# A change to a kernel

A Trainium2 kernel in raw Bass. Each change is traced through the code before it is run; then its result is given, and at the end why.

## The inputs

From the reference program:

~~~python
D_MODEL = 1024
BATCH = 1
SEQ = 1024
DEPTH = 1
DEC_BATCH = 8
DEC_SEQ = 4
PAST_LEN = 512
PAGE_SIZE = 128
MIX_WIDTH = D_MODEL
GDN_WIDTH = MIX_WIDTH // 2
GDN_HEADS = 4
GDN_DK = GDN_WIDTH // GDN_HEADS
GDN_DV = GDN_WIDTH // GDN_HEADS
GDN_CONV = 4
GDN_CHUNK = 64
DIFF_WIDTH = MIX_WIDTH - GDN_WIDTH
DIFF_HEADS = 4
DIFF_DV = DIFF_WIDTH // DIFF_HEADS
DIFF_DQK = DIFF_DV // 2
Q_BLOCK = 128
D_FF = 2816
FFN_CONV = 3
EPS = 1e-6
COL_GDN_Z = 3 * GDN_WIDTH
COL_GDN_B = 4 * GDN_WIDTH
COL_GDN_A = COL_GDN_B + GDN_HEADS
COL_DIFF = COL_GDN_A + GDN_HEADS
IN_COLS = COL_DIFF + 3 * DIFF_WIDTH
kernel_name = 'hybrid_gdn_diffattn_step'
~~~

The reference program's inputs, by name, type and shape:

~~~text
x_prompt: float32 [1, 1024, 1024]
x_sample: float32 [8, 4, 1024]
state_gdn_conv: float32 [1, 8, 3, 1536]
state_gdn_S: float32 [1, 8, 4, 128, 128]
cache_k: float32 [1, 40, 128, 4, 128]
cache_v: float32 [1, 40, 128, 4, 128]
page_table: int32 [8, 4]
state_ffn_conv: float32 [1, 8, 2, 5632]
attn_norm_g: float32 [1, 1024]
w_in: float32 [1, 1024, 3592]
gdn_conv_w: float32 [1, 4, 1536]
gdn_A_log: float32 [1, 4]
gdn_dt_bias: float32 [1, 4]
gdn_out_norm_g: float32 [1, 128]
diff_q_norm_g: float32 [1, 64]
diff_k_norm_g: float32 [1, 64]
diff_lambda_q1: float32 [1, 64]
diff_lambda_k1: float32 [1, 64]
diff_lambda_q2: float32 [1, 64]
diff_lambda_k2: float32 [1, 64]
diff_subln_g: float32 [1, 128]
w_out: float32 [1, 1024, 1024]
ffn_norm_g: float32 [1, 1024]
w_up: float32 [1, 1024, 5632]
ffn_conv_w: float32 [1, 3, 5632]
ffn_conv_b: float32 [1, 5632]
w_down: float32 [1, 2816, 1024]
~~~

## The kernel

This version passes the check below. Parts that the changes do not touch are left out, as marked.

~~~python
import math
from contextlib import ExitStack
import concourse.bass as bass
from concourse import mybir
F32 = mybir.dt.float32
F32R = mybir.dt.float32r
BF16 = mybir.dt.bfloat16
I32 = mybir.dt.int32
ALU = mybir.AluOpType
ACT = mybir.ActivationFunctionType
AX = mybir.AxisListType
P = 128
D = 1024
KT = D // P
SEQ = 1024
NB = 8
NL = 4
NS = NB * NL
T = SEQ + NS
NG = 3
TG = T // NG
H = 4
DH = 128
HALF = 64
# ... lines 25 to 31 left out
PAGE = 128
NPG = 4
# ... lines 34 to 37 left out
NLEV = 7
NT = SEQ // P
# ... lines 40 to 49 left out
def levels_done(turn, level, levels=NLEV):
# ... lines 51 to 53 left out
def over(ap, axis, shape):
    return ap.unsqueeze(axis).to_broadcast(shape)
def samples(buf, start, pad, lo, n):
    return buf[:, start:start + NB * (pad + NL)].rearrange("p (b c) -> p b c", b=NB)[:, :, lo:lo + n]
class Memory:
# ... lines 59 to 66 left out
        return self.nc.alloc_sbuf_tensor_at(name, shape, dt, offset=offset)
    def sb(self, name, shape, dt=F32):
        return self.at(name, shape, dt, self.take(math.prod(shape[1:]) * (2 if dt == BF16 else 4)))
    def ps(self, name, shape, dt=F32):
        return self.held.enter_context(self.nc.psum_tensor(name, shape, dt))
    def free(self):
        self.held.close()
def hybrid_step(nc, i, o):
    held = []
    def sem(name):
        held.append(nc.alloc_semaphore(name=name))
        return held[-1]
    def phase(step, *args):
        step(nc, *args, sem)
        nc.clear_and_free_semaphores(held)
        nc.all_engine_barrier()
# ... lines 83 to 88 stand in the diff
        "ones": keep.sb("ones", [P, P]),
        "cols": keep.sb("cols", [P, 2 * KT]),
# ... lines 91 to 93 left out
        "pages": keep.sb("pages", [1, NB * NPG], I32),
# ... lines 95 to 98 left out
    feat = keep.at("feat", [P, 5 * H, T], F32, feat_at)
    ba = keep.sb("ba", [P, NT + 1, 2 * H])
# ... lines 101 to 103 left out
    c["free"] = x_split.top
    phase(norm_and_projection, i, o, c, feat, ba, x_hi, x_lo, x_scratch, z_scratch)
    c["free"] = keep.top
# ... lines 107 to 113 stand in the diff
    o_hi = o_split.at("o_hi", [P, KT, T], F32R, o_at)
    o_lo = o_split.at("o_lo", [P, KT, T], F32R, o_at + 4 * KT * T)
    c["free"] = o_split.top
    phase(output_and_mlp, i, o, c, feat, o_hi, o_lo, o_at, feat_at, x_scratch)
# ... lines 118 to 125 left out
def norm_and_projection(nc, i, o, c, feat, ba, x_hi, x_lo, x_scratch, z_scratch, sem):
# ... lines 127 to 144 left out
    rows = m.at("rows", [20, P], F32, scale_at)
# ... lines 146 to 223 left out
    assert [u for u in uses if u[0] == "job"] == [("job", j) for j in range(NJ)]
    assert [u for u in uses if u[0] == "rows"] == [("rows", p) for p in range(NPIECE)]
# ... lines 226 to 248 left out
    with nc.Block() as block:
# ... lines 250 to 499 left out
                nc.vector.tensor_scalar(diag[t % 2][0:n, 0:n], c["ident"][0:n, 0:n], rstd[0:n, t:t + 1], None, ALU.mult
                                        ).then_inc(diag_made, 1)
# ... lines 502 to 638 left out
        def _(pe):
# ... lines 640 to 667 left out
            nc.tensor.transpose(psum[0][:, 0, 0:20], rows[:, :], c["ident"][0:20, 0:20]).then_inc(rows_turned, 1)
# ... lines 669 to 705 left out
            def gates(g):
# ... lines 707 to 750 left out
                    mm = nc.tensor.transpose(small[0:n, bank("rows", p), h * P:(h + 1) * P], src, c["ident"][:, :])
# ... lines 752 to 771 left out
def chunk_masks(nc, m, sem, n, name):
# ... lines 773 to 775 left out
    def emit(pool):
# ... lines 777 to 782 left out
        for t, fill in ((up, 0.0), (far, NEG)):
# ... lines 784 to 787 left out
            if blocks > 1:
                pool.wait_ge(ready, k)
                pool.affine_select(out=v, in_=v, compare_op=ALU.is_ge, fill=fill, base=0,
                                   pattern=[[-width, blocks], [0, width]], channel_multiplier=1).then_inc(ready, 1)
# ... lines 792 to 803 stand in the diff
        k += 1
        pool.wait_ge(made, k)
        pool.affine_select(out=v, in_=v, compare_op=ALU.is_ge, fill=0.0, base=0 if turned else -b,
                           pattern=[[-2 * b, n // (2 * b)], [0, b]], channel_multiplier=1).then_inc(made, 1)
        k += 1
        pool.wait_ge(made, k)
        pool.affine_select(out=v, in_=v, compare_op=ALU.is_ge, fill=0.0, base=(b if turned else 2 * b) - 1,
                           pattern=[[2 * b, n // (2 * b)], [0, b]], channel_multiplier=-1).then_inc(made, 1)
        k += 1
    return k
def load_page(queue, i, c, name, b, j):
# ... lines 815 to 833 stand in the diff
    side = m.ps("c_side", [P, 512])
# ... lines 835 to 843 left out
    made, made2 = sem("a_made"), sem("a_masks")
    v_in = [sem(f"a_v_in{s}") for s in range(2)]
# ... lines 846 to 866 stand in the diff
    group_end, count = [], 0
    for _, qb in units:
# ... lines 869 to 874 stand in the diff
        b = 1 << level
        return ap.rearrange("p h (a c) -> p (h a) c", c=2 * b)[:, :, odd * b:(odd + 1) * b]
    def toks(n):
        return slice(n * P, (n + 1) * P)
    def groups_of(a):
        return (units[a][1] + 4) // 4
    def group_size(a, g):
        return min(4, units[a][1] + 1 - 4 * g)
    def groups_until(a, g):
        return group_end[a] - groups_of(a) + g
    def beta(n):
# ... lines 886 to 901 stand in the diff
            sp.wait_ge(S_out, 16)
            sp.wait_ge(v_in[0], 32)
            sp.wait_ge(v_in[1], 32)
        @block.gpsimd
        def _(pool):
            def rows(n):
                if n >= 1:
                    pool.wait_ge(R_done, n)
# ... lines 910 to 937 stand in the diff
            pool.memset(ident16[:, :], 0.0).then_inc(made, 1)
            pool.memset(far16[:, :], 0.0).then_inc(made, 1)
            pool.wait_ge(made, 2)
            pool.affine_select(out=ident16[:, :], in_=ident16[:, :], compare_op=ALU.not_equal, fill=1.0, base=0,
# ... lines 942 to 979 stand in the diff
                mm.then_inc(KK_done, 1)
            def spread_beta(n):
                pe.wait_ge(rows_b, n + 1)
                pe.wait_ge(KE_ready, n + 1)
# ... lines 984 to 989 stand in the diff
            def turn_keys(n):
                pe.wait_ge(PT_ready, n + 1)
                for h in range(H):
# ... lines 993 to 1041 stand in the diff
                    pe.wait_ge(S_done, n)
                for h in range(H):
                    mm = nc.tensor.matmul(side[:, h * P:(h + 1) * P], wT[:, h, :], S[n % 2][:, h, :], start=True, stop=True)
                mm.then_inc(wS_done, 1)
            def state_next(n):
                pe.wait_ge(vn_ready, n + 1)
                for h in range(H):
                    mm = nc.tensor.matmul(side[:, h * P:(h + 1) * P], kdec[n % 2][:, h, :], vn[:, h, :], start=True, stop=True)
                mm.then_inc(S_product, 1)
            def state_out(n):
# ... lines 1052 to 1058 left out
            def scores(a):
# ... lines 1060 to 1073 left out
            def turn_map(a, g):
# ... lines 1075 to 1082 left out
                    mm = nc.tensor.transpose(turned_ps[:, j, :], e[a % NE][0][:, b * P:(b + 1) * P], c["ident"][:, :])
                mm.then_inc(turned, 1)
            def multiply(a):
                h, qb = units[a]
                pe.wait_ge(block_kept, group_end[a])
                pe.wait_ge(v_in[h % 2], 16 * (h // 2 + 1))
                for b in range(qb + 1):
                    mm = nc.tensor.matmul(out_ps, v[h % 2][:, b, :], mapT[:, b, :], start=(b == 0), stop=(b == qb))
                mm.then_inc(multiplied, 1)
            pe.wait_ge(ranks_made, 2)
# ... lines 1093 to 1154 stand in the diff
            def keep_gcum(n):
                act.wait_ge(C_done, n + 1)
                nc.scalar.copy(gcum[:, :], chain[1][:, 0:H]).then_inc(gcum_kept, 1)
                act.wait_ge(gcum_kept, n + 1)
                if n >= 1:
                    act.wait_ge(beg_ready, n)
# ... lines 1161 to 1167 stand in the diff
                act.wait_ge(maxed, 2 * a + x + 1)
                nc.scalar.activation(e[a % NE][x][:, 0:n], score[x][:, 0:n], ACT.Exp, bias=nmax[:, a % NE, x:x + 1],
                                     scale=1.0, accum_out=total[:, a % NE, x:x + 1]).then_inc(expd, 1)
            def keep_map(a, g):
                if g == 0 and a >= 1:
                    act.wait_ge(multiplied, a)
                act.wait_ge(turned, groups_until(a, g) + 1)
                k = group_size(a, g)
                nc.scalar.copy(mapT[:, 4 * g:4 * g + k, :], turned_ps[:, 0:k, :]).then_inc(block_kept, 1)
            def keep_out(a):
# ... lines 1178 to 1185 stand in the diff
                nc.scalar.copy(u[:, :, :], heads(chain[0][:, :])).then_inc(u_kept, 1)
            def keep_w(n):
                act.wait_ge(w_done, n + 1)
                nc.scalar.copy(wT[:, :, :], heads(chain[1][:, :])).then_inc(w_kept, 1)
            def keep_o(n):
                act.wait_ge(o_done, n + 1)
# ... lines 1192 to 1227 stand in the diff
                if n == 0:
                    dve.wait_ge(ranks_made, 2)
                dve.wait_ge(R_done, n + 1)
                dve.wait_ge(gcum_kept, n + 1)
                if n >= 1:
                    dve.wait_ge(kdec_ready, n)
                for h in range(H):
                    ins = nc.vector.scalar_tensor_tensor(out=ET[:, h, :], in0=side[:, h * P:(h + 1) * P], scalar=gcum[:, h:h + 1],
                                                         in1=far[:, :], op0=ALU.subtract, op1=ALU.add)
                ins.then_inc(arg_ready, 1)
            def keys_decayed(n):
# ... lines 1239 to 1245 stand in the diff
                dve.wait_ge(B_done, n + 1)
                nc.vector.tensor_tensor(AT[n % 2][:, :, :], heads(side[:, :]), AT[n % 2][:, :, :], ALU.mult).then_inc(AT_ready, 1)
            def queries_decayed(n):
                dve.wait_ge(KQ_done, n + 1)
                nc.vector.tensor_tensor(PT[n % 2][:, :, :], heads(side[:, :]), ET[:, :, :], ALU.mult).then_inc(PT_ready, 1)
            def keys_by_token(n):
                dve.wait_ge(kt_done, n + 1)
                dve.wait_ge(beg_ready, n + 1)
                nc.vector.tensor_tensor(kbg[n % 2][:, :, :], heads(side[:, :]), over(beg[:, :], 2, W4), ALU.mult).then_inc(kbg_ready, 1)
                nc.vector.tensor_tensor(kdec[n % 2][:, :, :], heads(side[:, :]), ET[:, :, P - 1:P].to_broadcast(W4), ALU.mult
                                        ).then_inc(kdec_ready, 1)
# ... lines 1257 to 1286 stand in the diff
                    dve.wait_ge(o_done, n)
                nc.vector.tensor_tensor(vn[:, :, :], u[:, :, :], heads(side[:, :]), ALU.subtract).then_inc(vn_ready, 1)
            def next_state(n):
                dve.wait_ge(S_product, n + 1)
                dve.wait_ge(decayed, n + 1)
                nc.vector.tensor_tensor(S[(n + 1) % 2][:, :, :], heads(side[:, :]), S_dec[:, :, :], ALU.add).then_inc(S_done, 1)
            def maxima(a):
                n = (units[a][1] + 1) * P
                dve.wait_ge(scored, 2 * a + 2)
                for x in range(2):
                    nc.vector.tensor_reduce(out=nmax[:, a % NE, x:x + 1], in_=score[x][:, 0:n], axis=AX.X, op=ALU.max,
                                            negate=True).then_inc(maxed, 1)
            def difference(a):
# ... lines 1300 to 1307 left out
                dve.wait_ge(weighted, a + 1)
# ... lines 1309 to 1347 stand in the diff
def sample_stage(nc, i, o, c, feat, ba, key_in, z_scratch, sem):
    m = Memory(nc, c["free"], c["limit"])
    LEV = 2
    R, C = [NS, H, NS], [NS, H, DH]
    row_g, row_b, ET, AT, PT, D, DT, M = (m.sb(f"s_{n}", R) for n in ("row_g", "row_b", "ET", "AT", "PT", "D", "DT", "M"))
    kbg, kdec, vb, vn = (m.sb(f"s_{n}", C) for n in ("kbg", "kdec", "vb", "vn"))
    e_row = m.sb("s_e_row", [P, H, NS])
# ... lines 1355 to 1362 left out
    NBT = 2
# ... lines 1364 to 1383 left out
    mask = m.sb("p_mask", [P, NBT, NS])
# ... lines 1385 to 1404 left out
    state_in, state_out = sem("s_state_in"), sem("s_state_out")
    own_made, mask_made, rows_ready, pe_done = (sem(f"s_{n}") for n in ("own_made", "mask_made", "rows_ready", "pe_done"))
    act_done, dve_done, wq_put, identity_put, decayed = (
        sem(f"s_{n}") for n in ("act_done", "dve_done", "wq_put", "identity_put", "decayed"))
    PE = {n: k + 1 for k, n in enumerate("gcum row beta KK KQ k_turned v_turned M0 D0 M1 D1 u w wqS vn_turned o "
                                         "S0 S1 S2 S3 S4 S5 S6 S7".split())}
# ... lines 1411 to 1415 left out
    v_in = [sem(f"p_v_in{b}") for b in range(NB)]
    made, setup_ps, setup_sb, q_put = sem("p_made"), sem("p_setup_ps"), sem("p_setup_sb"), sem("p_q_put")
    key_turned, key_kept = ([sem(f"p_{n}{x}") for x in range(2)] for n in ("key_turned", "key_kept"))
    scored, fresh_scored, masked, max_parts, maxed, expd, summed, inverse, weight, weighted, map_turned, map_kept, multiplied, out_kept, out_turned, out_added = (
# ... lines 1420 to 1425 left out
    def cols(ap, at, rows=NS):
# ... lines 1427 to 1450 left out
    with nc.Block() as block:
# ... lines 1452 to 1466 left out
        def _(pool):
# ... lines 1468 to 1470 left out
            nc.gpsimd.tensor_tensor(row_b[:, :, :], over(c["ident"][0:NS, 0:NS], 1, R), over(b_gate, 2, R), ALU.mult
                                    ).then_inc(rows_ready, 1)
# ... lines 1473 to 1487 left out
                nc.gpsimd.tensor_copy(t[:, :, :], over(c["ident"][0:NS, 0:NS], 1, R)).then_inc(identity_put, 1)
# ... lines 1489 to 1499 left out
            rows = sign_row[:, :].rearrange("p (a x l) -> p a x l", x=2, l=NL)
# ... lines 1501 to 1529 left out
            for h in range(H):
                mine = state[:, :, :].rearrange("p (b h) v -> p b h v", h=H)[:, :, h, :]
                last = e_row[:, h, :].rearrange("p (b l) -> p b l", b=NB)[:, :, NL - 1:NL]
# ... lines 1533 to 1565 left out
                    mm = nc.tensor.transpose(bank_b[0:NS, h * DH:(h + 1) * DH], (v if x else k)[:, h, :], c["ident"][:, :])
# ... lines 1567 to 1606 left out
                    mm = nc.tensor.transpose(bank_b[0:NS, h * DH:(h + 1) * DH], vnT[:, h, :], c["ident"][:, :])
# ... lines 1608 to 1623 left out
                    nc.tensor.transpose(fresh_ps[1][:, t * NS:(t + 1) * NS], maskT[:, t, :], c["ident"][0:NS, 0:NS])
# ... lines 1625 to 1663 left out
            def turn_map(t):
                pe.wait_ge(weighted, t + 1)
                for j in range(NPG):
                    nc.tensor.transpose(score[t][:, j * P:(j + 1) * P], e[t][:, j * PAGE:(j + 1) * PAGE], c["ident"][:, :])
                nc.tensor.transpose(fresh_ps[t][0:NS, 0:P], e[t][:, PAST:PAST + NS], c["ident"][:, :]).then_inc(map_turned, 1)
# ... lines 1669 to 1682 left out
                    mm = nc.tensor.transpose(fresh_ps[t][:, h * P:(h + 1) * P], out_rows[t][:, h * DH:(h + 1) * DH], c["ident"][:, :])
# ... lines 1684 to 1798 left out
            def exps(t):
                act.wait_ge(maxed, t + 1)
                nc.scalar.activation(e[t][:, 0:PAST], score[t][:, :], ACT.Exp, bias=stat[t][:, 2:3], scale=1.0,
                                     accum_out=stat[t][:, 3:4])
                nc.scalar.activation(e[t][:, PAST:PAST + NS], fresh[t][:, :], ACT.Exp, bias=stat[t][:, 2:3], scale=1.0,
                                     accum_out=stat[t][:, 4:5]).then_inc(expd, 1)
            def keep_out(t):
                act.wait_ge(multiplied, t + 1)
                nc.scalar.copy(out_rows[t], score[t][:, :]).then_inc(out_kept, 1)
# ... lines 1808 to 1994 left out
                nc.vector.tensor_copy(spread_r[:, x * SET:(x + 1) * SET, :], over(c["ident"][:, x:P:NS], 2, [P, SET, P])
                                      ).then_inc(spread_made, 1)
# ... lines 1997 to 2062 left out
def output_and_mlp(nc, i, o, c, feat, o_hi, o_lo, o_at, feat_at, x_scratch, sem):
# ... lines 2064 to 2069 left out
    NRW = NB * F_PAD + CF + 1
    Q = 11
    col = m.sb("f_col", [P, 2 * FT, NRW])
    rstd = m.sb("h_rstd", [P, T])
    rows = m.sb("f_rows", [NRW, Q * P])
# ... lines 2075 to 2432 left out
                    mm = nc.tensor.transpose(down[q][:, j * NRW:(j + 1) * NRW], rows[:, j * P:(j + 1) * P], c["ident"][0:NRW, 0:NRW])
# ... lines 2434 to 2507 left out
                    mm = nc.tensor.transpose(up[2 + q % 2][0:F_TAIL, j * P:(j + 1) * P], tail[:, 4 * q + j, :], c["ident"][:, :])
# ... lines 2509 to 2517 left out
                        mm = nc.tensor.transpose(up[2 + half][:, (n % 4) * P:(n % 4 + 1) * P], hT[:, t, n * P:(n + 1) * P], c["ident"][:, :])
# ... lines 2519 to 2542 left out
                    mm = nc.tensor.transpose(up[2 + half][0:NS, (t % 4) * P:(t % 4 + 1) * P], hT[:, t, SEQ:T], c["ident"][:, :])
# ... lines 2544 to 2569 left out
~~~

## The check

Each version is built for the chip and then run in the instruction-level simulator with its race detector on. The run must end, and the outputs must be finite and agree with the reference within bounds. A version can fail by a data race, a semaphore race, a deadlock, NaN or inf, wrong values, a read of memory that it has not written, or a refusal by the build. The simulator fills memory that was never written with NaN and refuses most reads of bytes that still belong to an earlier tile.

## Change 1, to the kernel above

~~~diff
--- before.py
+++ after.py
@@ -83,6 +83,8 @@
         held.clear()
     x_scratch = nc.dram_tensor("x_scratch", (P, KT, T), F32, kind="Internal").ap()
     z_scratch = nc.dram_tensor("z_scratch", (P, H, T), F32, kind="Internal").ap()
+    at_scratch = nc.dram_tensor("at_scratch", (2, H, P + 1, P), F32, kind="Internal").ap()
+    dd_scratch = nc.dram_tensor("dd_scratch", (2, 2, H, P + 1, P), F32, kind="Internal").ap()
     keep = Memory(nc)
     c = {
         "ident": keep.sb("ident", [P, P]),
@@ -107,7 +109,7 @@
     NK = 3
     c["limit"] = keep.limit - NK * 4 * NPG * GW
     key_in = [keep.at(f"p_key{s}", [P, NPG, GW], F32, c["limit"] + s * 4 * NPG * GW) for s in range(NK)]
-    phase(delta_and_attention, i, o, c, feat, ba, key_in)
+    phase(delta_and_attention, i, o, c, feat, ba, key_in, at_scratch, dd_scratch)
     phase(sample_stage, i, o, c, feat, ba, key_in, z_scratch)
     o_split = Memory(nc, keep.top)
     o_at = o_split.take(4 * 2 * KT * T)
@@ -792,12 +794,12 @@
                 k += 1
         return k
     return up, far, ready, emit
-def level_masks(pool, mask, levels, n, made, turned=False):
+def level_masks(pool, mask, levels, n, made, turned=False, first=0):
     pool.memset(mask, 0.0).then_inc(made, 1)
     pool.wait_ge(made, 1)
     k = 1
     for level in range(levels):
-        b = 1 << level
+        b = 1 << (first + level)
         v = mask[:, level, :].rearrange("p (a c) -> p a c", c=2 * b)[:, :, b:2 * b] if turned else \
             mask[:, level, :].rearrange("p (a c) -> p a c", c=2 * b)[:, :, 0:b]
         pool.memset(v, 1.0).then_inc(made, 1)
@@ -815,19 +817,28 @@
     cache = i[name][0].rearrange("n p h d -> n p (h d)")
     page = queue.value_load(c["pages"][0:1, b * NPG + j:b * NPG + j + 1], min_val=0, max_val=i[name].shape[1] - 1)
     return cache[bass.ds(page, 1)].rearrange("o (p c) w -> (o p) c w", c=NPG)
-def delta_and_attention(nc, i, o, c, feat, ba, key_in, sem):
+def delta_and_attention(nc, i, o, c, feat, ba, key_in, at_scratch, dd_scratch, sem):
     m = Memory(nc, c["free"], c["limit"])
     W4 = [P, H, P]
     NE = 2
+    SB16 = 16
+    NBLK = P // SB16
+    NLV = 3
+    LV0 = NLEV - NLV
     def pair_of(name, shape):
         return [m.sb(f"{name}{s}", shape) for s in range(2)]
-    e_row, AT, PT, kbg, kdec, vb, qg = (pair_of(n, W4) for n in ("c_e_row", "c_AT", "c_PT", "c_kbg", "c_kdec", "c_vb", "c_qg"))
+    AT, PT, kbg, kdec, vb, qg = (pair_of(n, W4) for n in ("c_AT", "c_PT", "c_kbg", "c_kdec", "c_vb", "c_qg"))
+    e_row = [m.sb(f"c_e_row{s}", W4) for s in range(3)]
     AT_off = pair_of("c_AT_off", W4)
-    row_g, row_b, ET, D, DT, M, u, wT, vn, S_dec = (
-        m.sb(f"c_{n}", W4) for n in ("row_g", "row_b", "ET", "D", "DT", "M", "u", "wT", "vn", "S_dec"))
+    row_g, row_b, ET, M, u, wT, vn, S_dec = (
+        m.sb(f"c_{n}", W4) for n in ("row_g", "row_b", "ET", "M", "u", "wT", "vn", "S_dec"))
+    DD = [m.sb(f"c_DD{s}", [P, 2 * H, P]) for s in range(2)]
+    blk = m.sb("c_blk", [H * NBLK, SB16, SB16])
+    blk_X = m.sb("c_blk_X", [H * NBLK, 2, SB16, SB16])
+    blk_t = m.sb("c_blk_t", [H * NBLK, SB16 * SB16 // 2])
     gcum, eg, beg = (m.sb(f"c_{n}", [P, H]) for n in ("gcum", "eg", "beg"))
     S = [m.sb(f"c_S{s}", W4) for s in range(2)]
-    mask = m.sb("c_mask", [P, NLEV, P])
+    mask = m.sb("c_mask", [P, NLV, P])
     up, far, ranks_made, emit_ranks = chunk_masks(nc, m, sem, P, "c")
     mask_made, state_zero = sem("c_mask_made"), sem("c_state_zero")
     chain = [m.ps(f"c_chain{b}", [P, 512]) for b in range(2)]
@@ -846,21 +857,22 @@
     scored, maxed, expd, inverted, weighted, scaled, mapped = (
         sem(f"a_{n}") for n in ("scored", "maxed", "expd", "inverted", "weighted", "scaled", "mapped"))
     turned, block_kept, multiplied, out_kept = (sem(f"a_{n}") for n in ("block_turned", "block_kept", "multiplied", "out_kept"))
-    rows_g, rows_b, beg_ready, qg_ready = (sem(f"c_{n}") for n in ("rows_g", "rows_b", "beg_ready", "qg_ready"))
-    cut = [sem(f"c_cut{k}") for k in range(NLEV)]
+    rows_g, rows_b, beg_ready, qg_ready, cut = (sem(f"c_{n}") for n in ("rows_g", "rows_b", "beg_ready", "qg_ready", "cut"))
     C_done, R_done, KK_done, B_done, KQ_done, kt_done, vt_done = (
         sem(f"c_{n}") for n in ("C_done", "R_done", "KK_done", "B_done", "KQ_done", "kt_done", "vt_done"))
-    first_done, M_done, D_done, u_done, w_done, wS_done, S_product, o_done = (
-        sem(f"c_{n}") for n in ("first_done", "M_done", "D_done", "u_done", "w_done", "wS_done", "S_product", "o_done"))
+    M_done, D_done, u_done, w_done, wS_done, S_product, o_done = (
+        sem(f"c_{n}") for n in ("M_done", "D_done", "u_done", "w_done", "wS_done", "S_product", "o_done"))
     gcum_kept, eg_ready, e_row_ready, ET_ready, M_kept, u_kept, w_kept, o_kept = (
         sem(f"c_{n}") for n in ("gcum_kept", "eg_ready", "e_row_ready", "ET_ready", "M_kept", "u_kept", "w_kept", "o_kept"))
     arg_ready, KE_ready, AT_ready, PT_ready, kbg_ready, kdec_ready, vb_ready = (
         sem(f"c_{n}") for n in ("arg_ready", "KE_ready", "AT_ready", "PT_ready", "kbg_ready", "kdec_ready", "vb_ready"))
     D_kept, DT_kept, decayed, vn_ready, S_done = (sem(f"c_{n}") for n in ("D_kept", "DT_kept", "decayed", "vn_ready", "S_done"))
     S_out, early_keys = sem("c_S_out"), sem("c_early_keys")
+    DD_zero, zero_out, at_out, blk_in, blk_step, blk_done, blk_out, DD_in = (
+        sem(f"c_{n}") for n in ("DD_zero", "zero_out", "at_out", "blk_in", "blk_step", "blk_done", "blk_out", "DD_in"))
     NC = NT
-    PER = 8
-    L = NLEV - 1
+    PER = 4
+    STEPS = 2 * (SB16 - 1)
     blocks = [qb for pair in zip(range(NT - 1, NT // 2 - 1, -1), range(NT // 2)) for qb in pair]
     units = [(h, qb) for h in range(H) for qb in blocks]
     NU = len(units)
@@ -869,6 +881,17 @@
         count += (qb + 4) // 4
         group_end.append(count)
     v_rows = o["v_prompt"].rearrange("a b (n p) h d -> p (a b n) h d", p=P)
+    EARLY = 3
+    plan, a = [], 0
+    for n in range(-1, NC):
+        for p in range(PER):
+            free = n < 0 and p >= EARLY or n == NC - 1 and a >= NU
+            plan.append((n, p, None if free else a, plan[-1][2] if plan else None))
+            a += not free
+    assert a == NU and plan[-1][2] is None
+    def diagonal(scratch):
+        return bass.AP(tensor=scratch.tensor, offset=scratch.offset,
+                       ap=[[SB16 * (P + 1), H * NBLK], [P, SB16], [1, SB16]])
     def heads(ap):
         return ap.rearrange("p (h t) -> p h t", h=H)
     def odd_even(ap, level, odd):
@@ -886,16 +909,36 @@
         return ba[:, n, 0:H]
     def log_decay(n):
         return ba[:, n, H:2 * H]
+    def D(n):
+        return DD[n % 2][:, 0:H, :]
+    def DT(n):
+        return DD[n % 2][:, H:2 * H, :]
     with nc.Block() as block:
         @block.sync
         def _(sp):
-            for h in range(H):
-                if h >= 2:
-                    sp.wait_ge(multiplied, (h - 1) * NT)
-                sp.dma_start(v[h % 2][:, :, :], v_rows[:, :, h, :]).then_inc(v_in[h % 2], 16)
-            for b in range(len(key_in)):
-                for j in range(NPG):
-                    sp.dma_start(key_in[b][j:PAGE:NPG, :, :], load_page(sp, i, c, "cache_k", b, j)).then_inc(early_keys, 16)
+            for h in range(2):
+                sp.dma_start(v[h][:, :, :], v_rows[:, :, h, :]).then_inc(v_in[h], 16)
+            for s in range(2):
+                sp.wait_ge(DD_zero, s + 1)
+                sp.dma_start(dd_scratch[s, :, :, 0:P, :].rearrange("x h p t -> p (x h) t"), DD[s][:, :, :]).then_inc(zero_out, 16)
+            for n in range(NC):
+                sp.wait_ge(AT_ready, n + 1)
+                sp.dma_start(at_scratch[n % 2, :, 0:P, :].rearrange("h p t -> p h t"), AT[n % 2][:, :, :]).then_inc(at_out, 16)
+                sp.wait_ge(at_out, 16 * (n + 1))
+                sp.dma_start(blk[:, :, :], diagonal(at_scratch[n % 2])).then_inc(blk_in, 16)
+                if n == 0:
+                    sp.wait_ge(zero_out, 32)
+                sp.wait_ge(blk_done, n + 1)
+                for x in range(2):
+                    sp.dma_start(diagonal(dd_scratch[n % 2, x]), blk_X[:, x, :, :]).then_inc(blk_out, 16)
+                sp.wait_ge(blk_out, 32 * (n + 1))
+                if n >= 2:
+                    sp.wait_ge(w_done, n - 1)
+                sp.dma_start(DD[n % 2][:, :, :], dd_scratch[n % 2, :, :, 0:P, :].rearrange("x h p t -> p (x h) t")).then_inc(DD_in, 16)
+                if n == 3:
+                    for b in range(len(key_in)):
+                        for j in range(NPG):
+                            sp.dma_start(key_in[b][j:PAGE:NPG, :, :], load_page(sp, i, c, "cache_k", b, j)).then_inc(early_keys, 16)
             sp.wait_ge(early_keys, 16 * NPG * len(key_in))
             sp.wait_ge(S_done, NC)
             sp.dma_start(o["gdn_S_prompt"][0, 0].rearrange("h k v -> k h v"), S[NC % 2][:, :, :]).then_inc(S_out, 16)
@@ -910,28 +953,45 @@
                     pool.wait_ge(B_done, n)
                 nc.gpsimd.tensor_tensor(row_g[:, :, :], over(up[:, :], 1, W4), over(log_decay(n), 2, W4), ALU.mult).then_inc(rows_g, 1)
                 nc.gpsimd.tensor_tensor(row_b[:, :, :], over(c["ident"][:, :], 1, W4), over(beta(n), 2, W4), ALU.mult).then_inc(rows_b, 1)
-            def gates(n):
+            def strengths(n):
                 pool.wait_ge(eg_ready, n + 1)
                 if n >= 1:
                     pool.wait_ge(kbg_ready, n)
                 nc.gpsimd.tensor_tensor(beg[:, :], eg[:, :], beta(n), ALU.mult).then_inc(beg_ready, 1)
+            def queries(n):
                 pool.wait_ge(e_row_ready, n + 1)
                 if n >= 2:
                     pool.wait_ge(o_done, n - 1)
-                nc.gpsimd.tensor_tensor(qg[n % 2][:, :, :], feat[:, 0:H, toks(n)], e_row[n % 2][:, :, :], ALU.mult).then_inc(qg_ready, 1)
+                nc.gpsimd.tensor_tensor(qg[n % 2][:, :, :], feat[:, 0:H, toks(n)], e_row[n % 3][:, :, :], ALU.mult).then_inc(qg_ready, 1)
             def cut_off(n, level):
+                q = NLV * n + level
                 pool.wait_ge(AT_ready, n + 1)
-                if level == 0 and n >= 1:
-                    pool.wait_ge(M_done, L * n)
-                if level == 1 and n >= 1:
-                    pool.wait_ge(M_done, L * n - 1)
-                if level == 2:
-                    pool.wait_ge(first_done, n + 1)
-                    pool.wait_ge(DT_kept, NLEV * n + 1)
-                if level >= 3:
-                    pool.wait_ge(M_done, L * n + level - 2)
-                nc.gpsimd.tensor_tensor(AT_off[level % 2][:, :, :], AT[n % 2][:, :, :], over(mask[:, level, :], 1, W4),
-                                        ALU.mult).then_inc(cut[level], 1)
+                if q >= 2:
+                    pool.wait_ge(M_done, q - 1)
+                nc.gpsimd.tensor_tensor(AT_off[q % 2][:, :, :], AT[n % 2][:, :, :], over(mask[:, level, :], 1, W4),
+                                        ALU.mult).then_inc(cut, 1)
+            def block_inverse(n):
+                k = (STEPS + 2) * n
+                X = blk_X[:, 0, :, :]
+                if n >= 1:
+                    pool.wait_ge(blk_out, 32 * n)
+                pool.memset(X, 0.0).then_inc(blk_step, 1)
+                pool.wait_ge(blk_step, k + 1)
+                pool.memset(X.rearrange("p i k -> p (i k)")[:, 0:SB16 * SB16:SB16 + 1], 1.0).then_inc(blk_step, 1)
+                k += 2
+                pool.wait_ge(blk_in, 16 * (n + 1))
+                for j in range(SB16 - 1):
+                    r, w = SB16 - 1 - j, j + 1
+                    t = blk_t[:, 0:r * w].rearrange("p (i k) -> p i k", k=w)
+                    below = blk_X[:, 0, j + 1:SB16, 0:w]
+                    pool.wait_ge(blk_step, k)
+                    nc.gpsimd.tensor_tensor(t, over(blk[:, j, j + 1:SB16], 2, [H * NBLK, r, w]),
+                                            over(blk_X[:, 0, j, 0:w], 1, [H * NBLK, r, w]), ALU.mult).then_inc(blk_step, 1)
+                    pool.wait_ge(blk_step, k + 1)
+                    nc.gpsimd.tensor_tensor(below, below, t, ALU.subtract).then_inc(blk_step, 1)
+                    k += 2
+                pool.wait_ge(blk_step, k)
+                nc.gpsimd.tensor_copy(blk_X[:, 1, :, :], X.rearrange("p i k -> p k i")).then_inc(blk_done, 1)
             emit_ranks(pool)
             pool.wait_ge(ranks_made, 2)
             rows(0)
@@ -942,38 +1002,40 @@
                                pattern=[[-1, P]], channel_multiplier=1).then_inc(made2, 1)
             pool.affine_select(out=far16[:, :], in_=far16[:, :], compare_op=ALU.is_ge, fill=NEG, base=0,
                                pattern=[[-1, P]], channel_multiplier=1).then_inc(made2, 1)
+            strengths(0)
+            for s in range(2):
+                pool.memset(DD[s][:, :, :], 0.0).then_inc(DD_zero, 1)
             pool.memset(S[0][:, :, :], 0.0).then_inc(state_zero, 1)
-            pool.wait_ge(mask_made, level_masks(pool, mask[:, :, :], NLEV, P, mask_made, turned=True))
-            gates(0)
-            cut_off(0, 1)
-            cut_off(0, 0)
-            rows(1)
-            for n in range(NC):
-                for level in range(2, NLEV):
-                    cut_off(n, level)
-                    if level == 5 and n + 1 < NC:
-                        gates(n + 1)
-                if n + 1 < NC:
-                    cut_off(n + 1, 1)
-                    cut_off(n + 1, 0)
+            pool.wait_ge(mask_made, level_masks(pool, mask[:, :, :], NLV, P, mask_made, turned=True, first=LV0))
+            for n in range(-1, NC):
+                if n >= 0:
+                    cut_off(n, 2)
                 if n + 2 < NC:
                     rows(n + 2)
+                if n + 1 < NC:
+                    cut_off(n + 1, 0)
+                    block_inverse(n + 1)
+                    queries(n + 1)
+                    cut_off(n + 1, 1)
+                if n + 2 < NC:
+                    strengths(n + 2)
         @block.tensor
         def _(pe):
             def cumulate(n):
-                if n >= 2:
-                    pe.wait_ge(w_kept, n - 1)
+                if n >= 1:
+                    pe.wait_ge(gcum_kept, n)
                 nc.tensor.matmul(chain[1][:, 0:H], up[:, :], log_decay(n), start=True, stop=True).then_inc(C_done, 1)
             def spread_decay(n):
                 pe.wait_ge(rows_g, n + 1)
                 if n >= 1:
-                    pe.wait_ge(vb_ready, n)
-                if n >= 2:
-                    pe.wait_ge(o_kept, n - 1)
+                    pe.wait_ge(kbg_ready, n)
+                    pe.wait_ge(kdec_ready, n)
                 nc.tensor.matmul(side[:, :], c["ones"][:, :], row_g[:, :, :], start=True, stop=True).then_inc(R_done, 1)
             def keys_keys(n):
                 pe.wait_ge(arg_ready, n + 1)
                 pe.wait_ge(e_row_ready, n + 1)
+                if n >= 1:
+                    pe.wait_ge(vb_ready, n)
                 for h in range(H):
                     k = feat[:, H + h, toks(n)]
                     mm = nc.tensor.matmul(side[:, h * P:(h + 1) * P], k, k, start=True, stop=True)
@@ -984,6 +1046,8 @@
                 nc.tensor.matmul(side[:, :], c["ones"][:, :], row_b[:, :, :], start=True, stop=True).then_inc(B_done, 1)
             def keys_queries(n):
                 pe.wait_ge(AT_ready, n + 1)
+                if n >= 2:
+                    pe.wait_ge(o_kept, n - 1)
                 for h in range(H):
                     mm = nc.tensor.matmul(side[:, h * P:(h + 1) * P], feat[:, H + h, toks(n)], feat[:, h, toks(n)], start=True, stop=True)
                 mm.then_inc(KQ_done, 1)
@@ -993,49 +1057,59 @@
                     mm = nc.tensor.transpose(side[:, h * P:(h + 1) * P], feat[:, H + h, toks(n)], c["ident"][:, :])
                 mm.then_inc(kt_done, 1)
             def turn_values(n):
+                if n + 1 < NC:
+                    pe.wait_ge(arg_ready, n + 2)
+                    pe.wait_ge(e_row_ready, n + 2)
                 pe.wait_ge(kbg_ready, n + 1)
                 pe.wait_ge(kdec_ready, n + 1)
                 for h in range(H):
                     mm = nc.tensor.transpose(side[:, h * P:(h + 1) * P], feat[:, 2 * H + h, toks(n)], c["ident"][:, :])
                 mm.then_inc(vt_done, 1)
-            def first_level(n):
-                pe.wait_ge(cut[0], n + 1)
-                if n >= 1:
-                    pe.wait_ge(u_kept, n)
-                for h in range(H):
-                    mm = nc.tensor.transpose(chain[0][:, h * P:(h + 1) * P], AT_off[0][:, h, :], c["ident"][:, :])
-                mm.then_inc(first_done, 1)
             def join(n, level):
-                pe.wait_ge(cut[level], n + 1)
-                pe.wait_ge(D_kept, L * n + level)
-                for h in range(H):
-                    mm = nc.tensor.matmul(chain[0][:, h * P:(h + 1) * P], AT_off[level % 2][:, h, :], D[:, h, :], start=True, stop=True)
+                q = NLV * n + level
+                pe.wait_ge(cut, q + 1)
+                if level == 0:
+                    pe.wait_ge(DD_in, 16 * (n + 1))
+                    if n >= 1:
+                        pe.wait_ge(u_kept, n)
+                else:
+                    pe.wait_ge(D_kept, (NLV - 1) * n + level)
+                for h in range(H):
+                    mm = nc.tensor.matmul(chain[0][:, h * P:(h + 1) * P], AT_off[q % 2][:, h, :], D(n)[:, h, :], start=True, stop=True)
                 mm.then_inc(M_done, 1)
             def extend(n, level):
-                pe.wait_ge(M_kept, L * n + level)
-                pe.wait_ge(DT_kept, NLEV * n + level)
-                if level == 1 and n + 1 < NC:
-                    pe.wait_ge(gcum_kept, n + 2)
-                for h in range(H):
-                    if level < L:
-                        nc.tensor.matmul(chain[1][:, h * HALF:(h + 1) * HALF], DT[:, h, :], odd_even(M[:, h:h + 1, :], level, 0),
+                q = NLV * n + level
+                pe.wait_ge(M_kept, q + 1)
+                if level == 0 and n >= 1:
+                    pe.wait_ge(w_kept, n)
+                if level >= 1:
+                    pe.wait_ge(DT_kept, q)
+                for h in range(H):
+                    if level < NLV - 1:
+                        nc.tensor.matmul(chain[1][:, h * HALF:(h + 1) * HALF], DT(n)[:, h, :], odd_even(M[:, h:h + 1, :], LV0 + level, 0),
                                          start=True, stop=True)
                     mm = nc.tensor.matmul(chain[1][:, (H + h) * HALF:(H + h + 1) * HALF], M[:, h, :],
-                                          odd_even(DT[:, h:h + 1, :], level, 1), start=True, stop=True)
+                                          odd_even(DT(n)[:, h:h + 1, :], LV0 + level, 1), start=True, stop=True)
                 mm.then_inc(D_done, 1)
             def solve_u(n):
-                pe.wait_ge(DT_kept, NLEV * (n + 1))
+                pe.wait_ge(DT_kept, NLV * (n + 1))
                 pe.wait_ge(vb_ready, n + 1)
                 for h in range(H):
-                    mm = nc.tensor.matmul(chain[0][:, h * P:(h + 1) * P], DT[:, h, :], vb[n % 2][:, h, :], start=True, stop=True)
+                    mm = nc.tensor.matmul(chain[0][:, h * P:(h + 1) * P], DT(n)[:, h, :], vb[n % 2][:, h, :], start=True, stop=True)
                 mm.then_inc(u_done, 1)
             def solve_w(n):
-                for h in range(H):
-                    mm = nc.tensor.matmul(chain[1][:, h * P:(h + 1) * P], kbg[n % 2][:, h, :], DT[:, h, :], start=True, stop=True)
+                if n + 2 < NC:
+                    pe.wait_ge(gcum_kept, n + 3)
+                for h in range(H):
+                    mm = nc.tensor.matmul(chain[1][:, h * P:(h + 1) * P], kbg[n % 2][:, h, :], DT(n)[:, h, :], start=True, stop=True)
                 mm.then_inc(w_done, 1)
             def state_w(n):
                 pe.wait_ge(w_kept, n + 1)
-                pe.wait_ge(vb_ready, min(n + 2, NC))
+                if n + 2 < NC:
+                    pe.wait_ge(AT_ready, n + 3)
+                else:
+                    pe.wait_ge(vb_ready, NC)
+                    pe.wait_ge(o_kept, n)
                 if n == 0:
                     pe.wait_ge(state_zero, 1)
                 if n >= 1:
@@ -1093,62 +1167,48 @@
             cumulate(0)
             spread_decay(0)
             pe.wait_ge(made2, 2)
-            scores(0)
-            keys_keys(0)
-            spread_beta(0)
-            keys_queries(0)
-            turn_keys(0)
-            turn_values(0)
-            for n in range(NC):
-                for p in range(PER):
-                    a, even = (PER * n + p) // 2, p % 2 == 0
-                    if p == 0:
-                        first_level(n)
-                    elif p < PER - 1:
+            for n, p, a, last in plan:
+                if n >= 0:
+                    if p < NLV:
                         join(n, p)
                     else:
                         solve_u(n)
-                    if p == 0 and n >= 1:
-                        state_w(n - 1)
-                    if p == 1 and n >= 1:
-                        state_next(n - 1)
-                    if p == 2 and n >= 1:
-                        state_out(n - 1)
-                    if n + 1 < NC:
-                        if p == 3:
-                            spread_decay(n + 1)
-                        if p == 4:
-                            keys_keys(n + 1)
-                        if p == 5:
-                            keys_queries(n + 1)
-                        if p == 6:
-                            turn_keys(n + 1)
-                        if p == 7:
-                            turn_values(n + 1)
-                    if not even and a >= 1 and groups_of(a - 1) == 2:
-                        turn_map(a - 1, 1)
-                    if p == 0:
-                        if n + 1 < NC:
-                            cumulate(n + 1)
-                    elif p < PER - 1:
+                if p == 0 and n + 1 < NC:
+                    keys_keys(n + 1)
+                if p == 1 and n >= 1:
+                    state_next(n - 1)
+                if p == 2 and n + 1 < NC:
+                    keys_queries(n + 1)
+                if p == 3 and n + 2 < NC:
+                    spread_decay(n + 2)
+                if a is not None:
+                    scores(a)
+                if p == 2 and n + 2 < NC:
+                    cumulate(n + 2)
+                if n >= 0:
+                    if p < NLV:
                         extend(n, p)
                     else:
                         solve_w(n)
-                    if p == 4 and n + 1 < NC:
-                        spread_beta(n + 1)
-                    if even:
-                        if a >= 1:
-                            scores(a)
-                            turn_map(a - 1, 0)
-                    elif a >= 1:
-                        multiply(a - 1)
+                if last is not None:
+                    turn_map(last, 0)
+                if p == 0 and n + 1 < NC:
+                    spread_beta(n + 1)
+                if p == 1 and n >= 1:
+                    state_out(n - 1)
+                if p == 2 and n + 1 < NC:
+                    turn_keys(n + 1)
+                if p == 3 and n + 1 < NC:
+                    turn_values(n + 1)
+                if last is not None and groups_of(last) == 2:
+                    turn_map(last, 1)
+                if p == 0 and n >= 1:
+                    state_w(n - 1)
+                if last is not None:
+                    multiply(last)
             state_w(NC - 1)
-            turn_map(NU - 1, 0)
             state_next(NC - 1)
-            if groups_of(NU - 1) == 2:
-                turn_map(NU - 1, 1)
             state_out(NC - 1)
-            multiply(NU - 1)
         @block.scalar
         def _(act):
             nc.scalar.preload_act_table(ACT.Exp)
@@ -1161,7 +1221,7 @@
                 nc.scalar.activation(eg[:, :], gcum[:, :], ACT.Exp).then_inc(eg_ready, 1)
             def decays(n):
                 act.wait_ge(arg_ready, n + 1)
-                nc.scalar.activation(e_row[n % 2][:, :, :], heads(side[:, :]), ACT.Exp).then_inc(e_row_ready, 1)
+                nc.scalar.activation(e_row[n % 3][:, :, :], heads(side[:, :]), ACT.Exp).then_inc(e_row_ready, 1)
                 nc.scalar.activation(ET[:, :, :], ET[:, :, :], ACT.Exp).then_inc(ET_ready, 1)
             def exps(a, x):
                 n = (units[a][1] + 1) * P
@@ -1178,8 +1238,10 @@
                 h, qb = units[a]
                 act.wait_ge(multiplied, a + 1)
                 nc.scalar.copy(feat[:, 3 * H + h, toks(qb)], out_ps).then_inc(out_kept, 1)
+                if a % NT == NT - 1 and h + 2 < H:
+                    nc.scalar.dma_start(v[h % 2][:, :, :], v_rows[:, :, h + 2, :]).then_inc(v_in[h % 2], 16)
             def keep_M(n, level):
-                act.wait_ge(M_done, L * n + level)
+                act.wait_ge(M_done, NLV * n + level + 1)
                 nc.scalar.copy(M[:, :, :], heads(chain[0][:, :])).then_inc(M_kept, 1)
             def keep_u(n):
                 act.wait_ge(u_done, n + 1)
@@ -1192,36 +1254,31 @@
                 nc.scalar.copy(feat[:, 0:H, toks(n)], heads(side[:, :])).then_inc(o_kept, 1)
             keep_gcum(0)
             decays(0)
-            for n in range(NC):
-                for p in range(PER):
-                    a, even = (PER * n + p) // 2, p % 2 == 0
-                    if 1 <= p < PER - 1:
+            for n, p, a, last in plan:
+                if n >= 0:
+                    if p < NLV:
                         keep_M(n, p)
-                    elif p == PER - 1:
+                    else:
                         keep_u(n)
-                    if p == 2 and n >= 1:
-                        keep_o(n - 1)
-                    if p == 3 and n + 1 < NC:
-                        decays(n + 1)
-                    if p == 0 and n + 1 < NC:
-                        keep_gcum(n + 1)
-                    if even:
-                        if a >= 1:
-                            keep_map(a - 1, 0)
-                    else:
-                        exps(a, 0)
-                        if a >= 1 and groups_of(a - 1) == 2:
-                            keep_map(a - 1, 1)
-                        if p == PER - 1:
-                            keep_w(n)
-                        exps(a, 1)
-                        if a >= 1:
-                            keep_out(a - 1)
-            keep_map(NU - 1, 0)
-            if groups_of(NU - 1) == 2:
-                keep_map(NU - 1, 1)
+                if p == 2 and n + 2 < NC:
+                    keep_gcum(n + 2)
+                if p == 3 and n + 2 < NC:
+                    decays(n + 2)
+                if last is not None:
+                    keep_map(last, 0)
+                if p == 3 and n >= 0:
+                    keep_w(n)
+                if a is not None:
+                    exps(a, 0)
+                if p == 1 and n >= 1:
+                    keep_o(n - 1)
+                if last is not None and groups_of(last) == 2:
+                    keep_map(last, 1)
+                if a is not None:
+                    exps(a, 1)
+                if last is not None:
+                    keep_out(last)
             keep_o(NC - 1)
-            keep_out(NU - 1)
         @block.vector
         def _(dve):
             def arguments(n):
@@ -1239,7 +1296,8 @@
                 dve.wait_ge(KK_done, n + 1)
                 dve.wait_ge(ET_ready, n + 1)
                 if n >= 2:
-                    dve.wait_ge(cut[NLEV - 1], n - 1)
+                    dve.wait_ge(cut, NLV * (n - 1))
+                    dve.wait_ge(at_out, 16 * (n - 1))
                 nc.vector.tensor_tensor(AT[n % 2][:, :, :], heads(side[:, :]), ET[:, :, :], ALU.mult).then_inc(KE_ready, 1)
             def keys_weighted(n):
                 dve.wait_ge(KE_ready, n + 1)
@@ -1257,30 +1315,25 @@
             def values_by_token(n):
                 dve.wait_ge(vt_done, n + 1)
                 nc.vector.tensor_tensor(vb[n % 2][:, :, :], heads(side[:, :]), over(beta(n), 2, W4), ALU.mult).then_inc(vb_ready, 1)
-            def first_inverse(n):
-                dve.wait_ge(first_done, n + 1)
-                if n >= 1:
-                    dve.wait_ge(w_done, n)
-                nc.vector.tensor_tensor(D[:, :, :], over(c["ident"][:, :], 1, W4), heads(chain[0][:, :]), ALU.subtract).then_inc(D_kept, 1)
-                nc.vector.tensor_tensor(DT[:, :, :], over(c["ident"][:, :], 1, W4), AT_off[0][:, :, :], ALU.subtract).then_inc(DT_kept, 1)
             def extended(n, level):
-                b = 1 << level
-                dve.wait_ge(D_done, L * n + level)
-                if level < L:
-                    d = odd_even(D[:, :, :], level, 0)
+                b = 1 << (LV0 + level)
+                dve.wait_ge(D_done, NLV * n + level + 1)
+                if level < NLV - 1:
+                    d = odd_even(D(n), LV0 + level, 0)
                     nc.vector.tensor_tensor(d, d, chain[1][:, 0:H * HALF].rearrange("p (a b) -> p a b", b=b), ALU.subtract
                                             ).then_inc(D_kept, 1)
-                d = odd_even(DT[:, :, :], level, 1)
+                d = odd_even(DT(n), LV0 + level, 1)
                 nc.vector.tensor_tensor(d, d, chain[1][:, H * HALF:2 * H * HALF].rearrange("p (a b) -> p a b", b=b), ALU.subtract
                                         ).then_inc(DT_kept, 1)
-            def new_values(n):
+            def decayed_state(n):
                 dve.wait_ge(e_row_ready, n + 1)
                 if n == 0:
                     dve.wait_ge(state_zero, 1)
                 if n >= 1:
                     dve.wait_ge(S_done, n)
-                nc.vector.tensor_tensor(S_dec[:, :, :], S[n % 2][:, :, :], e_row[n % 2][:, :, P - 1:P].to_broadcast(W4), ALU.mult
+                nc.vector.tensor_tensor(S_dec[:, :, :], S[n % 2][:, :, :], e_row[n % 3][:, :, P - 1:P].to_broadcast(W4), ALU.mult
                                         ).then_inc(decayed, 1)
+            def new_values(n):
                 dve.wait_ge(wS_done, n + 1)
                 dve.wait_ge(u_kept, n + 1)
                 if n >= 1:
@@ -1309,39 +1362,31 @@
                 nc.vector.scalar_tensor_tensor(out=e[s][0][:, 0:n], in0=e[s][1][:, 0:n], scalar=w2[:, s, 0:1],
                                                in1=e[s][0][:, 0:n], op0=ALU.mult, op1=ALU.add).then_inc(mapped, 1)
             arguments(0)
-            keys_decayed(0)
-            keys_weighted(0)
-            queries_decayed(0)
-            keys_by_token(0)
-            values_by_token(0)
-            for n in range(NC):
-                for p in range(PER):
-                    a, even = (PER * n + p) // 2, p % 2 == 0
-                    if p == 0:
-                        first_inverse(n)
-                        if n >= 1:
-                            new_values(n - 1)
-                    if p == 1 and n >= 1:
-                        next_state(n - 1)
-                    if n + 1 < NC:
-                        if p == 3:
-                            arguments(n + 1)
-                        if p == 4:
-                            keys_decayed(n + 1)
-                        if p == 5:
-                            queries_decayed(n + 1)
-                        if p == 6:
-                            keys_by_token(n + 1)
-                        if p == 7:
-                            values_by_token(n + 1)
-                    if 1 <= p < PER - 1:
-                        extended(n, p)
-                    if p == 4 and n + 1 < NC:
-                        keys_weighted(n + 1)
-                    if even:
-                        maxima(a)
-                    else:
-                        difference(a)
+            for n, p, a, last in plan:
+                if p == 0 and n + 1 < NC:
+                    keys_decayed(n + 1)
+                if p == 1 and n >= 1:
+                    next_state(n - 1)
+                if p == 2 and n + 1 < NC:
+                    queries_decayed(n + 1)
+                if p == 3 and n + 2 < NC:
+                    arguments(n + 2)
+                if a is not None:
+                    maxima(a)
+                if n >= 0 and p < NLV:
+                    extended(n, p)
+                if p == 0 and n + 1 < NC:
+                    keys_weighted(n + 1)
+                if p == 0 and n >= 1:
+                    decayed_state(n - 1)
+                    new_values(n - 1)
+                if p == 2 and n + 1 < NC:
+                    keys_by_token(n + 1)
+                if p == 3 and n + 1 < NC:
+                    values_by_token(n + 1)
+                if a is not None:
+                    difference(a)
+            decayed_state(NC - 1)
             new_values(NC - 1)
             next_state(NC - 1)
     m.free()
~~~

### Trace

1. The diff in order:
   - The top level adds DRAM buffers `at_scratch` and `dd_scratch` and passes them on.
   - `level_masks` gains `first`.
   - Set-up: `e_row` gets three slots, D and DT become `DD[2]`, `blk*` buffers appear, the mask has 3 levels, `cut` is one semaphore, and eight semaphores are new.
   - `plan` replaces the old loops, with PER = 4.
   - SP runs the DRAM round trip.
   - Pool gains `block_inverse`, `strengths` and `queries`.
   - PE reorders its uses of `side` and `chain` and moves several waits. ACT takes over the later `v` loads. DVE loses `first_inverse`.

2. Geometry of the diagonal view. Its partition step is 16·129 = 2064, and eight blocks give 16512 = 129·128, one head, so 32 partitions cover 4 heads × 8 blocks. Block a starts at row 16a, column 16a and never touches the pad row. Elements outside the diagonal blocks of `dd_scratch` come from the zero DMA, and `zero_out` 32 is awaited before the first block write. Closed.

3. Mathematics. `blk[:, j, i]` is AT[j, i] = A[i, j], and the loop subtracts A[i,j]·X[j] for i > j, which is forward substitution for (I+A)^-1. At j = 0, r = 15 and w = 1; at j = 7, r·w = 64, within the 128 elements of `blk_t`; at j = 14, r = 1 and w = 15. D takes X and DT takes its transpose. The remaining levels have b = 16, 32, 64, as `first=LV0` with LV0 = 4 gives in both mask and `odd_even`. Values agree.

4. `blk_step`. Two memsets plus 30 steps make 32 per chunk, which equals STEPS+2. Each dependent Pool instruction waits for its predecessor, as the Trainium skill's GPSIMD page asks when another core's bytes may matter. For chunk 1, k begins at 32. Closed.

5. DRAM and reload ordering. SP waits for `at_out` before reading blocks and for `blk_out` before loading DD. Could chunk n+1's DD load fill chunk n's `DD_in` wait? `cut_off(n+1, 0)` waits M_done 3n+2, hence after `join(n,1)`, and `block_inverse(n+1)` follows it on Pool; SP needs its `blk_done`. The earlier wait has already passed. Reuse of `DD[n%2]` waits `w_done` n-1, the last reader of chunk n-2. The same M_done chain orders a new `dd_scratch` write after the load two chunks back. Closed.

6. `plan`. At n = -1 units 0, 1, 2 run and p = 3 is free; n = 0..6 run 3..30; n = 7, p = 0 runs 31. Unit 2 is finished at (-1,3) and unit 31 at (7,1). The assertion holds.

7. `side` order. `spread_decay(1)` waits kbg and kdec of chunk 0; `turn_values(0)` waits `arg_ready` 2 and `e_row_ready` 2; `keys_keys(1)` waits `vb_ready` 1; `state_w(n-1)` waits `AT_ready` n+2; `keys_queries(n+1)` waits `o_kept` n. Every printed reader is covered.

8. `e_row` with three slots. `decays(n+2)` overwrites the slot of chunk n-1. `decayed_state(n-1)` precedes `arguments(n+2)` on DVE, and ACT waits for `arg_ready`. The `queries(n-1)` reader depends on the wait inside `state_out`, which is left out. Nothing printed contradicts it.

9. Deadlock, middle trip n = 3. Pool's `strengths(4)` needs `kbg_ready` 4, given in slot (2,2). ACT's `keep_gcum(5)` needs `beg_ready` 5, which is `strengths(4)`, issued after `cut_off(3,1)` with M_done 9. `join(3,0)` supplies 10 for `cut_off(3,2)`. No cycle appears in the printed lines. For the `v` loads, ACT at a = 7 has `multiplied` 8 before overwriting `v[0]`. Closed.

10. `chain[1]`. It is `[P, 512]` float32, 2 KiB per partition: one whole bank. Slot (0,2) on PE runs `join(0,2)`, `keys_queries(1)`, `scores(5)`, `cumulate(2)`, `extend(0,2)`. Is the bank idle when `cumulate(2)` writes columns 0:4? Its own wait is `pe.wait_ge(gcum_kept, n)` with 2. The previous user was `extend(0,1)`, read by `extended(0,1)` in two DVE instructions: the D half, then `.then_inc(D_kept, 1)`; then columns 256:512, then `.then_inc(DT_kept, 1)`. `join(0,2)` waits `D_kept` 2, which orders only the D half. The wait for `DT_kept` 2 stands in `extend(0,2)`, after `cumulate`. `keys_queries(1)` needs only `AT_ready` 2, from slot (0,0). The waits in `scores` are left out; its printed neighbours, `maxima` and `exps` of the preceding unit, do not follow the DT subtraction. So the DT read and the cumulative write have no printed order.

11. The other side of the same write. `keep_gcum(2)` on ACT copies `chain[1][:, 0:H]` and gives `gcum_kept` 3. The next PE writer of that bank is `extend(0,2)`, filling columns 256:512 (at level == NLV-1 the first half is skipped). It waits `M_kept` 3 and `DT_kept` 2. In ACT's slot (0,2), `keep_M(0,2)` raises `M_kept` to 3 and `keep_gcum(2)` comes immediately after. Thus the event that releases the extend also precedes the copy, and the two tend to run together. The removed line `pe.wait_ge(gcum_kept, n + 2)` in `extend` covered this; its replacement is in `solve_w`, one slot later. The columns are disjoint, so the copied values would be right if bytes alone mattered, and `start=True` clears bits, not data. The Trainium skill's PSUM page says that a TensorE write and a ScalarE or VectorE access in one bank and quadrant collide even at disjoint columns. All 128 partitions are used by both, so the quadrants coincide. This repeats for n = 0..5.

12. Space. `e_row` adds 2 KiB, `DD` 4 KiB net, `blk*` 3.5 KiB, and the mask saves 2 KiB: about 7.5 KiB per partition. The total cannot be formed from the printed lines.

13. Weighing. The round trip, the block inverse and the deadlock checks close. The unordered sharing of `chain[1]` stays open in two places, and the ACT copy beside `extend(n,2)` is likely on every schedule. The forecast is a PSUM bank conflict, first reachable in chunk 0 at slot p = 2. The doubt is whether the detector judges by bank or only by overlapping bytes; by bytes alone the version would probably pass.

Verdict before the run: it fails with a data race (chance of passing: 40 in 100).

### Result

The version failed with a data race.

~~~text
PsumBankConflict: PSUM bank conflict (core 0): PE WRITE(c_chain1) and the earlier DVE READ(c_chain1) both use PSUM bank 1, partitions 0-31, and nothing orders them: the earlier instruction is DVE instruction #289 and engine PE is only synchronized with DVE instructions through #288.
Prior Instruction I-6646 : DVE TensorTensor out=[dt.float32@c_DD0_3499_set+544:[[1024, 128], [64, 8], [1, 32]]] in=[dt.float32@c_DD0_3499_set+544:[[1024, 128], [64, 8], [1, 32]], dt.float32@c_chain1_set+256:[[512, 128], [1, 256]]] op=AluOpType.subtract  update:S[c_DT_kept]++1
Current Instruction I-4698 :  PE Matmult wait:S[c_gcum_kept]>=2 out=[dt.float32@c_chain1_set:[[512, 128], [1, 4]]] in=[dt.float32@ba_59_set+20:[[72, 128], [1, 4]], dt.float32@c_up_3510_set:[[128, 128], [1, 128]]] start_tensor_calc=True stop_tensor_calc=True tile_size=(128, 128) tile_position=(0, 0)  update:S[c_C_done]++1
~~~

## Trying a fix

Step 10 found it: `cumulate(2)` waits `c_gcum_kept` 2 while DVE #289, the DT half of `extended(0, 1)`, reads `c_chain1`. `cumulate(n)` needs `DT_kept` 3(n-2)+2. Step 11's slip needs `gcum_kept` n+3 before `extend(n, 2)`; the wait moves there from `solve_w`.

~~~diff
--- before.py
+++ after.py
@@ -1025,4 +1025,6 @@
                 if n >= 1:
                     pe.wait_ge(gcum_kept, n)
+                if n >= 2:
+                    pe.wait_ge(DT_kept, NLV * (n - 2) + 2)
                 nc.tensor.matmul(chain[1][:, 0:H], up[:, :], log_decay(n), start=True, stop=True).then_inc(C_done, 1)
             def spread_decay(n):
@@ -1085,4 +1087,6 @@
                 if level >= 1:
                     pe.wait_ge(DT_kept, q)
+                if level == NLV - 1 and n + 2 < NC:
+                    pe.wait_ge(gcum_kept, n + 3)
                 for h in range(H):
                     if level < NLV - 1:
@@ -1099,6 +1103,4 @@
                 mm.then_inc(u_done, 1)
             def solve_w(n):
-                if n + 2 < NC:
-                    pe.wait_ge(gcum_kept, n + 3)
                 for h in range(H):
                     mm = nc.tensor.matmul(chain[1][:, h * P:(h + 1) * P], kbg[n % 2][:, h, :], DT(n)[:, h, :], start=True, stop=True)
~~~

Both handovers of `chain[1]` become ordered. No cycle arises: `extended(n, 1)` depends on PE work issued before `cumulate(n + 2)`, and `keep_gcum(n + 2)` needs that product and `strengths(n + 1)`, which precedes `cut_off(n, 2)` on Pool, already needed by `join(n, 2)`. For n of 6 and 7 no wait is added. The printed handovers of `side` and `chain[0]` close; a second conflict in the left-out attention lines is the main risk. Chance of passing: 82 in 100.

The patched version passed the check.

The pass confirms that both handovers of `chain[1]` may be ordered without a deadlock; the patched version was not run on a chip. By the code the patch cures the fault and keeps the change. It gives up only the overlap of `cumulate` with the DT subtraction and of `keep_gcum` with `extend` at the last level. The second hunk pair was not run apart, so that conflict is read from the code.

## Why change 1 failed

The deciding rule is that two engines must not be in one PSUM bank and quadrant together, even at disjoint columns. It comes from the Trainium skill's PSUM page, and the run agrees. By that page the two, if they overlap in time on a chip, raise `PSUM_COLLISION`, and the reader mostly gets wrong data.

In the original kernel `cumulate(n + 1)` stood at p == 0 and, from n = 1 on, waited for `w_kept` n, given by a copy of the whole bank after every `extended` of chunk n-1.

The trace in hindsight. Step 10 decided it and names the very pair in the message. One statement is false, in step 8; it does not touch the verdict. The result settles step 13's doubt: the detector judges by bank, since columns 0:4 and 256:512 are disjoint. It also settles step 10's reservation: the left-out waits in `scores` did not order the DT read.

Step 11's second fault, `keep_gcum(2)` beside `extend(0,2)`, never showed in a message: the first run stopped earlier, and the patched version already orders the pair.

Step 8 says that the `queries(n-1)` reader depends on the left-out `state_out`. Printed lines order it already: Pool issues `rows(n+2)` two trips after `queries(n-1)`, `spread_decay(n+2)` waits for `rows_g` n+3, `arguments(n+2)` waits for its `R_done`, and `decays(n+2)` waits for `arg_ready`. Step 12 could not form the total; the pass of the patched version shows that it fits.

To carry over. When a small matmul moves between other uses of one PSUM bank, check that every earlier access of another engine to the same bank and quadrant is ordered before that matmul, by a wait of its own or through a chain of waits, and that the matmul's own reader is ordered in the same way before the next access there by another engine. Where one function issues two reads with two semaphores, a wait for the first does not cover the second.
